# A change to a kernel

A Trainium2 kernel in Tile. Each change is traced through the code before it is run; then its result is given, and at the end why.

## The inputs

From the reference program:

~~~python
D_MODEL = 1024
BATCH = 1
SEQ = 256
DEPTH = 1
MEM_LEN = 256
MOBA_HEADS = 8
MOBA_HEAD_DIM = 64
MOBA_BLOCK = 256
MOBA_TOPK = 3
MOBA_Q_CHUNK = 32
RET_HEADS = 4
RET_QK_DIM = 128
RET_V_DIM = 128
RET_CHUNK = 128
ROPE_BASE = 10000.0
MEM_HEADS = 4
MEM_HEAD_DIM = 128
REL_BUCKETS = 32
REL_MAX_DIST = 2048
D_FF = 2816
CONV_WIDTH = 3
EPS = 1e-6
NEG_INF = -1e30
MOBA_W = MOBA_HEADS * MOBA_HEAD_DIM
RET_QK_W = RET_HEADS * RET_QK_DIM
RET_V_W = RET_HEADS * RET_V_DIM
MEM_W = MEM_HEADS * MEM_HEAD_DIM
IN_SIZES = (MOBA_W, MOBA_W, MOBA_W, RET_QK_W, RET_QK_W, RET_V_W, RET_V_W, MEM_W, D_MODEL, D_MODEL, D_MODEL)
IN_SPLIT_AT = tuple(int(s) for s in np.cumsum(IN_SIZES)[:-1])
D_IN = int(sum(IN_SIZES))
kernel_name = "hybrid_moba_retention_memory_block"
_drawn_inputs = setup_inputs
def setup_inputs(seed: int = 0) -> dict:
    key = jax.random.key(seed)
    ks = jax.random.split(key, 18)
    f32 = jnp.float32
    L = DEPTH
    def dense(k, shape, fan_in):
        return jax.random.normal(k, shape, f32) * fan_in ** -0.5
    def gain(k, shape):
        return 1.0 + 0.02 * jax.random.normal(k, shape, f32)
    return {
        "x": jax.random.normal(ks[0], (BATCH, SEQ, D_MODEL), f32),
        "mem": jax.random.normal(ks[1], (BATCH, MEM_LEN, D_MODEL), f32),
        "g_mix": gain(ks[2], (L, D_MODEL)),
        "w_in": dense(ks[3], (L, D_MODEL, D_IN), D_MODEL),
        "rel_bias": 0.5 * jax.random.normal(ks[4], (REL_BUCKETS, MOBA_HEADS), f32),
        "ret_gn_gain": gain(ks[5], (L, RET_V_W)),
        "g_mem": gain(ks[6], (L, D_MODEL)),
        "w_mem_kv": dense(ks[7], (L, D_MODEL, 2 * MEM_W), D_MODEL),
        "w_br_attn": dense(ks[8], (L, MOBA_W, D_MODEL), MOBA_W),
        "w_br_ret": dense(ks[9], (L, RET_V_W, D_MODEL), RET_V_W),
        "w_br_mem": dense(ks[10], (L, MEM_W, D_MODEL), MEM_W),
        "w_out": dense(ks[11], (L, D_MODEL, D_MODEL), D_MODEL),
        "g_ffn": gain(ks[12], (L, D_MODEL)),
        "w_up": dense(ks[13], (L, D_MODEL, 2 * D_FF), D_MODEL),
        "conv_w": dense(ks[14], (L, CONV_WIDTH, 2 * D_FF), CONV_WIDTH),
        "conv_b": 0.02 * jax.random.normal(ks[15], (L, 2 * D_FF), f32),
        "w_down": dense(ks[16], (L, D_FF, D_MODEL), D_FF),
        "g_final": gain(ks[17], (D_MODEL,)),
    }
def setup_inputs(seed=0):
    import zlib
    import numpy as np
    out = dict(_drawn_inputs(seed))
    spreads = {}
    factors = {'g_mix': 3.677,
     'ret_gn_gain': 7.899,
     'g_mem': 8.0,
     'g_ffn': 13.132,
     'conv_b': 12.597,
     'g_final': 8.229,
     'rel_bias': 2.822}
    for name, (base, spread) in spreads.items():
        noise = np.random.default_rng([zlib.crc32(name.encode()), seed]).standard_normal(out[name].shape)
        drawn = base * np.exp(spread * noise) if base else spread * noise
        out[name] = jnp.asarray(drawn.astype(out[name].dtype))
    for name, factor in factors.items():
        out[name] = (out[name] * factor).astype(out[name].dtype)
    return out
~~~

## The kernel

This version passes the check below.

~~~python
from collections import defaultdict
from contextlib import ExitStack
import numpy as np
import concourse.bass as bass
import concourse.tile as tile
from concourse import mybir
from concourse._compat import with_exitstack
FT = mybir.dt.float32
FR = mybir.dt.float32r
AF = mybir.ActivationFunctionType
OP = mybir.AluOpType
AX = mybir.AxisListType
P = 128
D = 1024
T = 256
KD = D // P
DFF = 2816
NF = DFF // P
EPS = 1e-6
NEG = -1e30
G_MEM, G_FFN, CONV_W, CONV_B = 0, 8, 16, 16 + 3 * 2 * NF
NPAR = CONV_B + 2 * NF
C_ID, C_COS, C_SIN, C_DEC, C_QIN, C_KOUT = 0, 128, 384, 640, 1152, 1664
NCONST = 1668
NREL = 384
NQ = 150
LA = 3
WARM = 16
PASSES = ((0, 0), (0, 1), (1, 0))
DEFER = 4
LAST = 3
@with_exitstack
def block_kernel(ctx, tc, w, xt, mt, par, cst, onehot, relb, gng, gfin, out):
    nc = tc.nc
    pool = lambda name, **k: ctx.enter_context(tc.tile_pool(name=name, bufs=1, **k))
    consts = pool("consts")
    rawp = pool("raw")
    wsp = pool("wsplit")
    act = pool("act")
    psp = pool("ps", space=bass.MemoryType.PSUM)
    dram = pool("dram", space=bass.MemoryType.DRAM)
    mixes = ExitStack()
    mix = mixes.enter_context(tc.tile_pool(name="mix", bufs=1))
    ctx.enter_context(tc.manual_schedule())
    def mm_ps():
        return psp.tile([P, 512], FT, name="mm", bufs=3)
    def s_ps():
        return psp.tile([P, 512], FT, name="sps", bufs=2)
    def t_ps():
        return psp.tile([P, 512], FT, name="tps", bufs=2)
    def y_ps():
        return psp.tile([P, 512], FT, name="yps", bufs=1)
    def raw8():
        return rawp.tile([P, 2048], FT, name="raw", bufs=4)
    def big8():
        return act.tile([P, 8 + 2048], FT, name="big8", bufs=2)
    def act16():
        return act.tile([P, 2, KD, T], FR, name="act16", bufs=2)
    def w2():
        return act.tile([P, 512], FT, name="w2", bufs=8)
    def qk_tile():
        return mix.tile([P, 4, T], FT, name="qk", bufs=2)
    def v_tile():
        return mix.tile([P, 2, 512], FT, name="vv", bufs=2)
    def yt_tile():
        return mix.tile([P, 2, 4, T], FR, name="yt", bufs=4)
    def kt(a):
        return a.rearrange("p (k t) -> p k t", t=T)
    def heads(a):
        return a.rearrange("p (h c) -> p h c", c=P)
    def bc2(a):
        return a[:, None, :].to_broadcast([P, 2, T])
    works = defaultdict(list)
    def at(p, fn, *args):
        works[p].append((fn, args))
    def tick():
        for fn, args in works.pop(count["used"] - 1, ()):
            fn(*args)
    raws, pieces = [], []
    count = {"used": 0}
    def load_ahead(n):
        while len(raws) < min(n, NQ // 2):
            raws.append(raw8())
            nc.sync.dma_start(raws[-1], w[len(raws) - 1])
    def piece_tiles():
        pieces.append((wsp.tile([P, 1024], FR, name="whi", bufs=4),
                       wsp.tile([P, 1024], FR, name="wlo", bufs=4)))
    def split_cols(q, a, b):
        hi, lo = pieces[q]
        r = raws[q // 2][:, 1024 * (q % 2) + a:1024 * (q % 2) + b]
        nc.scalar.copy(hi[:, a:b], r)
        nc.vector.tensor_tensor(out=lo[:, a:b], in0=r, in1=hi[:, a:b].bitcast(FT), op=OP.subtract)
    def piece():
        while len(pieces) < min(NQ, count["used"] + 1 + LA):
            q = len(pieces)
            load_ahead(q // 2 + 3)
            piece_tiles()
            split_cols(q, 0, 1024)
        count["used"] += 1
        return pieces[count["used"] - 1]
    def split_to(dst, s, src):
        nc.scalar.copy(dst[:, 0, s], src)
        nc.vector.tensor_tensor(out=dst[:, 1, s], in0=src, in1=dst[:, 0, s].bitcast(FT), op=OP.subtract)
    def proj_b(src, evac):
        ps = [mm_ps(), mm_ps()]
        for i in range(4):
            hi, lo = piece()
            for kk in range(2):
                k = 2 * i + kk
                wh, wl = hi[:, 512 * kk:512 * kk + 512], lo[:, 512 * kk:512 * kk + 512]
                for t in range(2):
                    xh, xl = src[:, 0, k, P * t:P * t + P], src[:, 1, k, P * t:P * t + P]
                    nc.tensor.matmul(ps[t], xh, wh, start=(k == 0), stop=False)
                    nc.tensor.matmul(ps[t], xl, wh, start=False, stop=False)
                    nc.tensor.matmul(ps[t], xh, wl, start=False, stop=(k == KD - 1))
            tick()
        for t in range(2):
            evac(t, ps[t])
    def unit(p, hi, lo, o, step, src, nk):
        order = [(k, a, b) for k in range(nk - 2) for a, b in PASSES]
        order += [(k, a, 0) for k in (nk - 2, nk - 1) for a in (0, 1)] + [(k, 0, 1) for k in (nk - 2, nk - 1)]
        for i, (k, a, b) in enumerate(order):
            wk = (hi, lo)[a][:, o + step * k:o + step * k + P]
            nc.tensor.matmul(p, wk, src[:, b, k], start=(i == 0), stop=(i == len(order) - 1))
    def proj_a(src, banks=1):
        ps = [mm_ps() for b in range(banks)]
        for f in range(2):
            hi, lo = piece()
            unit(ps[f % banks][:, T * f:T * f + T], hi, lo, 0, P, src, KD)
            tick()
        return kt(ps[0]) if banks == 1 else [kt(p)[:, f] for f, p in enumerate(ps)]
    def rsqrt(dst, ss, n, scale):
        v = act.tile([P, 2], FT, name="rs", bufs=3)
        nc.vector.tensor_scalar(v[:, :n], ss, scale, EPS, op0=OP.mult, op1=OP.add)
        nc.gpsimd.tensor_tensor(out=dst, in0=v[:, :n], in1=mhalf[:, :n], op=OP.pow)
    def squares(src, acc, i, scalar):
        v = src[:, 2 * i:2 * i + 2]
        sq = kt(w2()) if i else acc
        if scalar:
            nc.scalar.activation(sq, v, AF.Square)
        else:
            nc.gpsimd.tensor_tensor(out=sq, in0=v, in1=v, op=OP.mult)
        if i:
            nc.gpsimd.tensor_tensor(out=acc, in0=acc, in1=sq, op=OP.add)
        if i == 3:
            nc.gpsimd.tensor_tensor(out=acc[:, 0], in0=acc[:, 0], in1=acc[:, 1], op=OP.add)
    def gained(dst, k, src, g):
        nc.scalar.activation(dst[:, 0, k], src, AF.Copy, scale=g)
        nc.vector.scalar_tensor_tensor(dst[:, 1, k], src, g, dst[:, 0, k].bitcast(FT), op0=OP.mult, op1=OP.subtract)
    class Norm:
        def __init__(self, name, src, g, acc):
            self.src, self.g, self.acc = src, g, acc
            self.col = consts.tile([P, 2], FT, name=name + "r")
            self.row = consts.tile([P, T], FT, name=name + "b")
            self.out, self.tm = None, {}
        def factor_col(self):
            ps = t_ps()
            for t in range(2):
                nc.tensor.matmul(ps[:, t:t + 1], self.acc[:, 0, P * t:P * t + P], one, start=True, stop=True)
            rsqrt(self.col, ps[:, 0:2], 2, 1.0 / D)
        def factor_row(self):
            ps = t_ps()
            for t in range(2):
                nc.tensor.transpose(ps[:, P * t:P * t + P], self.col[:, t:t + 1].to_broadcast([P, P]), ident)
            nc.vector.tensor_copy(self.row, ps[:, :T])
        def scaled(self, i):
            self.tm[i] = kt(w2())
            nc.gpsimd.tensor_tensor(out=self.tm[i], in0=self.src[:, 2 * i:2 * i + 2], in1=bc2(self.row), op=OP.mult)
        def split(self, i):
            if i == 0:
                self.out = act16()
            tm = self.tm.pop(i)
            for f in range(2):
                k = 2 * i + f
                gained(self.out, k, tm[:, f], self.g[:, k:k + 1])
        def set(self, col, row, scaled, split):
            at(col, self.factor_col)
            at(row, self.factor_row)
            for i in range(4):
                at(scaled, self.scaled, i)
                at(split + i, self.split, i)
    xs = big8()
    xr = kt(xs[:, 8:])
    for i in range(2):
        raws.append(raw8())
    w0, w1 = raws
    for k in range(KD):
        if k < 2 or k % 2 == 0:
            a = 8 + T * k if k else 0
            b = 8 + T * (k + 1 if k < 2 else k + 2)
            nc.sync.dma_start(xs[:, a:b], xt[:, a:b])
        wk, a = (w0, w1)[k // 4], 512 * (k % 4)
        nc.sync.dma_start(wk[:, a:a + 512], w[k // 4, :, a:a + 512])
    ct = consts.tile([P, NCONST], FT, name="ct")
    ident = ct[:, C_ID:C_ID + P]
    pr = consts.tile([P, NPAR], FT, name="pr")
    raws.append(raw8())
    for a in (0, 1024):
        nc.sync.dma_start(raws[2][:, a:a + 1024], w[2, :, a:a + 1024])
    nc.sync.dma_start(ct[:, :P], cst[:, :P])
    nc.sync.dma_start(pr, par)
    ms = big8()
    mr = kt(ms[:, 8:])
    load_ahead(4)
    nc.sync.dma_start(ms[:, 8:], mt)
    rb_sb = consts.tile([32, 8], FT, name="rb_sb")
    nc.sync.dma_start(rb_sb, relb)
    oh_sb = w2()[:32, :NREL]
    nc.sync.dma_start(oh_sb, onehot)
    mhalf = consts.tile([P, 2], FT, name="mhalf")
    nc.vector.memset(mhalf, -0.5)
    one = consts.tile([P, 1], FT, name="one")
    nc.vector.memset(one, 1.0)
    zero = consts.tile([P, T], FR, name="zero")
    nc.vector.tensor_scalar(zero, mhalf[:, 0:1].to_broadcast([P, T]), 0.0, None, op0=OP.mult)
    nc.scalar.activation(act.tile([P, 2], FT, name="rs", bufs=3), mhalf, AF.Copy)
    wps = t_ps()
    for i in range(WARM):
        nc.tensor.matmul(wps[:, :T], zero[:, :P], zero, start=True, stop=True)
    xg = act16()
    nx = Norm("nx", xr, xs, kt(w2()))
    for k in range(KD):
        gained(xg, k, xr[:, k], xs[:, k:k + 1])
        if k % 2 == 0:
            piece_tiles()
        split_cols(k // 2, 512 * (k % 2), 512 * (k % 2) + 512)
        if k % 2 == 1:
            squares(xr, nx.acc, k // 2, k > 4)
    def plain_v(dst):
        return lambda t, ps: nc.scalar.copy(dst[:, t], ps)
    vr = v_tile()
    proj_b(xg, plain_v(vr))
    nx.set(4, 6, 6, 8)
    nm = Norm("nm", mr, pr[:, G_MEM:G_MEM + KD], kt(w2()))
    for i in range(4):
        at(10 + i // 2, squares, mr, nm.acc, i, True)
    nm.set(13, 14, 14, 16)
    hank = mix.tile([P, 8, 384], FT, name="hank")
    rel_d = dram.tile([8, NREL], FT, name="rel_d")
    tb = w2()[:8, :NREL]
    def rel_bias():
        ps = t_ps()
        nc.tensor.matmul(ps[:8, :NREL], rb_sb, oh_sb, start=True, stop=True)
        nc.vector.tensor_copy(tb, ps[:8, :NREL])
        nc.vector.memset(tb[:, :127], NEG)
    def rel_skew():
        base = rel_d[0:1, 0:1]
        for c0, n in ((0, 128), (128, 256)):
            nc.sync.dma_start(hank[:, :, c0:c0 + n],
                              bass.AP(tensor=base.tensor, offset=base.offset,
                                      ap=[[1, P], [NREL, 8], [1, n]]))
    at(7, rel_bias)
    at(9, nc.sync.dma_start, rel_d, tb)
    at(10, nc.sync.dma_start, ct[:, P:], cst[:, P:])
    at(12, rel_skew)
    qa, ka, va = qk_tile(), qk_tile(), v_tile()
    for dst in (qa, ka):
        for u in range(2):
            def late(d=dst[:, 2 * u:2 * u + 2], ps=proj_a(xg)):
                nc.vector.tensor_tensor(out=d, in0=ps, in1=bc2(nx.row), op=OP.mult)
            at(count["used"], late)
    xn = nx.out
    proj_b(xn, plain_v(va))
    ya = yt_tile()
    asc = 64 ** -0.5
    mo = {}
    halves = ((1, slice(0, 256)), (0, slice(256, 384)))
    def moba_s(h):
        f, pp = h // 2, slice(64 * (h % 2), 64 * (h % 2) + 64)
        sp = s_ps()
        nc.tensor.matmul(sp[:, 0:256], qa[pp, f, 128:256], ka[pp, f, :], start=True, stop=True)
        nc.tensor.matmul(sp[:, 256:384], qa[pp, f, 0:128], ka[pp, f, 0:128], start=True, stop=True)
        sb = w2()
        nc.vector.scalar_tensor_tensor(sb[:, :384], sp[:, :384], asc, hank[:, h, ::-1], op0=OP.mult, op1=OP.add)
        mx = act.tile([P, 2], FT, name="amx", bufs=2)
        for t, s in halves:
            nc.vector.tensor_reduce(out=mx[:, t:t + 1], in_=sb[:, s], axis=AX.X, op=OP.max, negate=True)
        mo["p", h] = sb, mx
    def moba_e(h):
        sb, mx = mo["p", h]
        sm = act.tile([P, 2], FT, name="asm", bufs=2)
        for t, s in halves:
            nc.scalar.activation(sb[:, s], sb[:, s], AF.Exp, bias=mx[:, t:t + 1], accum_out=sm[:, t:t + 1])
        mo["p", h] = sb, sm
    def moba_n(h):
        sb, sm = mo["p", h]
        ri = act.tile([P, 2], FT, name="ari", bufs=2)
        nc.vector.reciprocal(ri, sm)
        for t, s in halves:
            nc.vector.tensor_scalar(sb[:, s], sb[:, s], ri[:, t:t + 1], None, op0=OP.mult)
    def moba_t(h):
        sb, tp, pt = mo.pop(("p", h))[0], t_ps(), w2()
        nc.tensor.transpose(tp[:, 0:128], sb[:, 256:384], ident)
        nc.tensor.transpose(tp[:, 128:256], sb[:, 0:128], ident)
        nc.tensor.transpose(tp[:, 256:384], sb[:, 128:256], ident)
        nc.scalar.copy(pt[:, :384], tp[:, :384])
        mo["t", h] = pt
    def moba_v(f):
        if f % 2 == 0:
            mo["y"] = y_ps()
        o = T * (f % 2)
        for j, a in enumerate((0, 128)):
            for hh in range(2):
                h = 2 * f + hh
                src = mo["t", h][:, 0:256] if j == 0 else mo["t", h][:, 256:384]
                nc.tensor.matmul(mo["y"][64 * hh:64 * hh + 64, o + a:o + 256], va[:, j, 64 * h:64 * h + 64],
                                 src, start=(j == 0), stop=(j == 1))
    def moba_y(i):
        split_to(ya, slice(2 * i, 2 * i + 2), kt(mo["y"]))
    for f in range(4):
        b = 16 + 3 * f
        at(b + 5, moba_v, f)
        if f % 2 == 1:
            at(b + 6, moba_y, f // 2)
        for hh in range(2):
            at(b + hh + 3, moba_t, 2 * f + hh)
            at(b + hh + 2, moba_n, 2 * f + hh)
            at(b + hh + 1, moba_e, 2 * f + hh)
            at(b + hh, moba_s, 2 * f + hh)
    qm, km = yt_tile(), yt_tile()
    vm = act.tile([P, 8 + 2048], FR, name="big8", bufs=2)[:, 8:].rearrange("p (a m f) -> p a m f", a=2, m=2)
    for u in range(2):
        split_to(qm, slice(2 * u, 2 * u + 2), proj_a(xn))
    for u in range(2):
        split_to(km, slice(2 * u, 2 * u + 2), proj_a(nm.out))
    proj_b(nm.out, lambda t, ps: split_to(vm, t, ps))
    ym = yt_tile()
    msc = 128 ** -0.5
    me = {}
    def mem_s(h):
        sp, pm = s_ps(), kt(w2())
        for t in range(2):
            for i, (a, b) in enumerate(PASSES):
                nc.tensor.matmul(sp[:, T * t:T * t + T], qm[:, a, h, P * t:P * t + P], km[:, b, h],
                                 start=(i == 0), stop=(i == 2))
        mx, neg = [act.tile([P, 2], FT, name=n, bufs=2) for n in ("mmx", "mnm")]
        nc.vector.tensor_reduce(out=mx[:, :, None], in_=kt(sp), axis=AX.X, op=OP.max)
        nc.vector.tensor_scalar(neg, mx, -msc, None, op0=OP.mult)
        me["p", h] = pm, sp, neg
    def mem_e(h):
        pm, sp, neg = me["p", h]
        sm = act.tile([P, 2], FT, name="msm", bufs=2)
        for t in range(2):
            nc.scalar.activation(pm[:, t], sp[:, T * t:T * t + T], AF.Exp, bias=neg[:, t:t + 1],
                                 scale=msc, accum_out=sm[:, t:t + 1])
        me["p", h] = pm, sm
    def mem_n(h):
        pm, sm = me["p", h]
        ri = act.tile([P, 2], FT, name="mri", bufs=2)
        nc.vector.reciprocal(ri, sm)
        for t in range(2):
            nc.vector.tensor_scalar(pm[:, t], pm[:, t], ri[:, t:t + 1], None, op0=OP.mult)
    def mem_t(h):
        pm, tp = me.pop(("p", h))[0], t_ps()
        pt = act.tile([P, 2, 512], FR, name="pt", bufs=1)
        for m in range(2):
            for t in range(2):
                nc.tensor.transpose(tp[:, T * m + P * t:T * m + P * t + P], pm[:, t, P * m:P * m + P], ident)
        split_to(pt, slice(0, 512), tp)
        me["t", h] = pt
    def mem_v(h):
        if h % 2 == 0:
            me["y"] = y_ps()
        o = T * (h % 2)
        for m in range(2):
            for i, (a, b) in enumerate(PASSES):
                nc.tensor.matmul(me["y"][:, o:o + T], vm[:, a, m, P * h:P * h + P], me["t", h][:, b, T * m:T * m + T],
                                 start=(m == 0 and i == 0), stop=(m == 1 and i == 2))
    def mem_y(i):
        split_to(ym, slice(2 * i, 2 * i + 2), kt(me["y"]))
    for h in range(4):
        b = 30 + 3 * h
        at(b + 4, mem_v, h)
        if h % 2 == 1:
            at(b + 5, mem_y, h // 2)
        at(b + 3, mem_t, h)
        at(b + 2, mem_n, h)
        at(b + 1, mem_e, h)
        at(b, mem_s, h)
    cos, sin = ct[:, C_COS:C_COS + T], ct[:, C_SIN:C_SIN + T]
    gnb = mix.tile([P, 512], FT, name="gnb")
    at(30, nc.sync.dma_start, gnb, bass.AP(tensor=gng.tensor, offset=gng.offset, ap=[[0, P], [1, 512]]))
    qr, kr, gr = qk_tile(), qk_tile(), v_tile()
    for dst in (qr, kr):
        for u in range(2):
            ps = proj_a(xn)
            d, tmp = dst[:, 2 * u:2 * u + 2], kt(w2())
            nc.vector.tensor_tensor(out=d, in0=ps, in1=bc2(cos), op=OP.mult)
            for a, b in ((0, 64), (64, 0)):
                nc.vector.tensor_tensor(out=tmp[a:a + 64], in0=ps[b:b + 64],
                                        in1=sin[b:b + 64, None, :].to_broadcast([64, 2, T]), op=OP.mult)
            nc.gpsimd.tensor_tensor(out=d, in0=d, in1=tmp, op=OP.add)
    proj_b(xn, plain_v(gr))
    yr = yt_tile()
    dec = ct[:, C_DEC:C_DEC + 512]
    qin = ct[:, C_QIN:C_QIN + 512]
    re = {}
    def ret_k():
        re["k"] = act.tile([P, 4], FT, name="rk", bufs=1)
        nc.vector.tensor_scalar(re["k"], ct[:, C_KOUT:C_KOUT + 4], nx.col[:, 0:1], None, op0=OP.mult)
    def ret_x():
        sp, sd = s_ps(), w2()
        for h in range(4):
            nc.tensor.matmul(sp[:, P * h:P * h + P], kr[:, h, 0:P], qr[:, h, P:T], start=True, stop=True)
        for h in range(4):
            o = slice(P * h, P * h + P)
            nc.vector.scalar_tensor_tensor(sd[:, o], sp[:, o], re["k"][:, h:h + 1], qin[:, o], op0=OP.mult, op1=OP.mult)
        re["x"] = heads(sd)
    def ret_gate(t):
        re["g", t] = w2()
        nc.scalar.activation(re["g", t], gr[:, t], AF.Sigmoid)
    def ret_gain(t):
        nc.vector.tensor_mul(gr[:, t], gr[:, t], re.pop(("g", t)))
        nc.gpsimd.tensor_tensor(out=gr[:, t], in0=gr[:, t], in1=gnb, op=OP.mult)
    def ret_s(n):
        sp, c = s_ps(), slice(P * n, P * n + P)
        for h in range(4):
            nc.tensor.matmul(sp[:, P * h:P * h + P], kr[:, h, c], qr[:, h, c], start=True, stop=True)
        sd = w2()
        nc.vector.scalar_tensor_tensor(sd, sp, nx.col[:, n:n + 1], dec, op0=OP.mult, op1=OP.mult)
        re["sd", n] = heads(sd)
    def ret_y(n):
        yp, sd = y_ps(), re.pop(("sd", n))
        for h in range(4):
            o = slice(P * h, P * h + P)
            nc.tensor.matmul(yp[:, o], sd[:, h], vr[:, n, o], start=True, stop=(n == 0))
            if n == 1:
                nc.tensor.matmul(yp[:, o], re["x"][:, h], vr[:, 0, o], start=False, stop=True)
        bs = act.tile([P, 4, 6], FT, name="bs", bufs=1)
        mv = act.tile([P, 4, 2], FT, name="mv", bufs=1)
        rg = act.tile([P, 4], FT, name="rg", bufs=1)
        for h in range(4):
            nc.vector.bn_stats(bs[:, h], yp[:, P * h:P * h + P])
            nc.vector.bn_aggr(mv[:, h], bs[:, h])
        for i in range(2):
            rsqrt(rg[:, 2 * i:2 * i + 2], mv[:, 2 * i:2 * i + 2, 1], 2, 1.0)
        re["y", n] = yp, mv, rg
    def ret_n(n):
        yp, mv, rg = re.pop(("y", n))
        yn = heads(w2())
        for h in range(4):
            nc.vector.tensor_scalar(yn[:, h], yp[:, P * h:P * h + P], mv[:, h, 0:1], rg[:, h:h + 1],
                                    op0=OP.subtract, op1=OP.mult)
        nc.vector.tensor_mul(yn, yn, heads(gr[:, n]))
        re["n", n] = yn
    def ret_t(n):
        yn = re.pop(("n", n))
        if n == 0:
            re["t"] = [t_ps(), t_ps()]
        for h in range(4):
            o = T * (h % 2) + P * n
            nc.tensor.transpose(re["t"][h // 2][:, o:o + P], yn[:, h], ident)
    def ret_split(i):
        split_to(yr, slice(2 * i, 2 * i + 2), kt(re["t"][i]))
    for p, fn, *args in ((41, ret_k), (43, ret_gate, 0), (44, ret_gain, 0), (45, ret_s, 0),
                         (46, ret_gate, 1), (46, ret_y, 0), (47, ret_gain, 1), (48, ret_n, 0), (49, ret_s, 1), (50, ret_x),
                         (51, ret_t, 0), (51, ret_y, 1), (53, ret_n, 1), (55, ret_t, 1),
                         (56, ret_split, 0), (57, ret_split, 1)):
        at(p + 3, fn, *args)
    x2 = {}
    def load_x():
        x2["x"] = kt(raw8())
        nc.sync.dma_start(x2["x"], xt[:, 8:].rearrange("p (k t) -> p k t", t=T))
    at(70, load_x)
    mrg = kt(big8()[:, 8:])
    for bi, y in enumerate((ya, ym, yr)):
        for fp in range(4):
            z = proj_a(xn)
            hi, lo = piece()
            sg = kt(w2())
            nc.scalar.activation(sg, z, AF.Sigmoid)
            last = (bi, fp) == (2, 3)
            bps = [mm_ps() for f in range(1 + last)]
            for f in range(2):
                unit(bps[f * last][:, T * f:T * f + T], hi, lo, P * f, T, y, 4)
            bp = kt(bps[0])
            tick()
            m = mrg[:, 2 * fp:2 * fp + 2]
            if bi == 0:
                nc.vector.tensor_tensor(out=m, in0=bp, in1=sg, op=OP.mult)
            elif bi == 1:
                tm = kt(w2())
                nc.vector.tensor_tensor(out=tm, in0=bp, in1=sg, op=OP.mult)
                nc.gpsimd.tensor_tensor(out=m, in0=m, in1=tm, op=OP.add)
            else:
                if fp == 0:
                    mh = act16()
                tms = [w2()[:, :T] for f in range(2)]
                for f in range(2):
                    nc.vector.tensor_tensor(out=tms[f], in0=kt(bps[f * last])[:, f], in1=sg[:, f], op=OP.mult)
                    nc.vector.tensor_tensor(out=tms[f], in0=m[:, f], in1=tms[f], op=OP.add)
                for f in range(2):
                    split_to(mh, 2 * fp + f, tms[f])
    hg = act16()
    hT = kt(big8()[:, 8:])
    mixes.close()
    ffn = pool("ffn")
    nh = Norm("nh", hT, pr[:, G_FFN:G_FFN + KD], kt(w2()))
    for u in range(4):
        ps = proj_a(mh, 2)
        s = slice(2 * u, 2 * u + 2)
        for k in (2 * u, 2 * u + 1):
            nc.vector.tensor_tensor(out=hT[:, k], in0=ps[k % 2], in1=x2["x"][:, k], op=OP.add)
        for k in (2 * u, 2 * u + 1):
            gained(hg, k, hT[:, k], nh.g[:, k:k + 1])
        sq = nh.acc if u == 0 else kt(w2())
        nc.scalar.activation(sq, hT[:, s], AF.Square)
        if u:
            nc.vector.tensor_tensor(out=nh.acc, in0=nh.acc, in1=sq, op=OP.add)
        if u == 3:
            nc.vector.tensor_tensor(out=nh.acc[:, 0], in0=nh.acc[:, 0], in1=nh.acc[:, 1], op=OP.add)
    hN = ffn.tile([P, 2, D], FT, name="hN")
    def token_major(t, hf):
        tp = t_ps()
        for j in range(4):
            nc.tensor.transpose(tp[:, P * j:P * j + P], hT[:, 4 * hf + j, P * t:P * t + P], ident)
        nc.scalar.copy(hN[:, t, 512 * hf:512 * hf + 512], tp)
    U0 = 84
    nh.set(U0 + 1, U0 + 2, U0 + 2, U0 + 3)
    for i in range(4):
        at(U0 + 20 + 4 * i, token_major, i // 2, i % 2)
    gfb = ffn.tile([P, D], FT, name="gfb")
    nc.sync.dma_start(gfb, bass.AP(tensor=gfin.tensor, offset=gfin.offset, ap=[[0, P], [1, D]]))
    ah = ffn.tile([P, 2, NF, T], FR, name="ah")
    acs = {}
    def cw(i, f):
        return pr[:, CONV_W + i * 2 * NF + f:CONV_W + i * 2 * NF + f + 1]
    def conv(f, ps):
        acs[f] = ac = kt(w2())
        for i in range(2):
            c = f + NF * i
            nc.scalar.activation(ac[:, i], ps[:, i], AF.Identity, bias=pr[:, CONV_B + c:CONV_B + c + 1],
                                 scale=cw(2, c))
        for s in (1, 2):
            for i in range(2):
                c = f + NF * i
                nc.vector.scalar_tensor_tensor(ac[:, i, s:], ps[:, i, :T - s], cw(2 - s, c), ac[:, i, s:],
                                               op0=OP.mult, op1=OP.add)
    def gate(f):
        ac = acs[f]
        nc.scalar.activation(ac[:, 0], ac[:, 0], AF.Gelu)
        nc.vector.tensor_mul(ac[:, 0], ac[:, 0], ac[:, 1])
    def keep(f):
        split_to(ah, f, acs.pop(f)[:, 0])
    for f in range(NF):
        ps = proj_a(hg if f < DEFER else nh.out)
        p = count["used"]
        if f < DEFER:
            def late(ps=ps, f=f, us=kt(w2())):
                nc.vector.tensor_tensor(out=us, in0=ps, in1=bc2(nh.row), op=OP.mult)
                at(U0 + 7 + 10 * f, conv, f, us)
            at(p, late)
            p = U0 + 7 + 10 * f
        else:
            conv(f, ps)
        at(p + 1, gate, f)
        at(p + 2, keep, f)
    groups = [[(0, 512, t_ps()), (512, 1024, t_ps())],
              [(0, 512, s_ps()), (512, 768, y_ps()), (768, 1024, s_ps())]]
    def down(f, hi, lo, t, a, b, ps):
        xh, xl = ah[:, 0, f, P * t:P * t + P], ah[:, 1, f, P * t:P * t + P]
        p = ps[:, :b - a]
        nc.tensor.matmul(p, xh, hi[:, a:b], start=(f == 0), stop=False)
        nc.tensor.matmul(p, xl, hi[:, a:b], start=False, stop=False)
        nc.tensor.matmul(p, xh, lo[:, a:b], start=False, stop=(f == NF - 1))
    for f in range(NF - LAST):
        hi, lo = piece()
        for t in range(2):
            for g in groups[t]:
                down(f, hi, lo, t, *g)
        tick()
    ws = [piece() for _ in range(LAST)]
    assert not works
    outv = out.rearrange("(t p) d -> p t d", p=P)
    ros, sums = [], [[], []]
    def add(t, i):
        a, b, ps = groups[t][i]
        for j in range(LAST):
            down(NF - LAST + j, *ws[j], t, a, b, ps)
        hv = hN[:, t, a:b]
        nc.vector.tensor_tensor(out=hv, in0=ps[:, :b - a], in1=hv, op=OP.add)
    def square(t, i):
        a, b, ps = groups[t][i]
        ss = act.tile([P, 1], FT, name="oss", bufs=4)
        nc.scalar.activation(w2()[:, :b - a], hN[:, t, a:b], AF.Square, accum_out=ss)
        sums[t].append(ss)
    def gain(t):
        nc.gpsimd.tensor_tensor(out=hN[:, t, :512], in0=hN[:, t, :512], in1=gfb[:, :512], op=OP.mult)
    def mean(t, i):
        v = act.tile([P, 1], FT, name="osv", bufs=4)
        nc.vector.tensor_scalar(v, sums[t][i], 1.0 / D, sums[t][i - 1] if i else EPS, op0=OP.mult, op1=OP.add)
        sums[t][i] = v
    def factor(t):
        ros.append(act.tile([P, 1], FT, name="ro", bufs=2))
        nc.gpsimd.tensor_tensor(out=ros[t], in0=sums[t][-1], in1=mhalf[:, :1], op=OP.pow)
    def finish(t):
        nc.vector.scalar_tensor_tensor(hN[:, t, 512:], hN[:, t, 512:], ros[t], gfb[:, 512:], op0=OP.mult, op1=OP.mult)
        nc.scalar.activation(hN[:, t, :512], hN[:, t, :512], AF.Copy, scale=ros[t])
        nc.sync.dma_start(outv[:, t, 512:], hN[:, t, 512:])
        nc.scalar.dma_start(outv[:, t, :512], hN[:, t, :512])
    for i in range(2):
        add(0, i)
        square(0, i)
        mean(0, i)
        if i == 0:
            gain(0)
    factor(0)
    add(1, 0)
    finish(0)
    square(1, 0)
    gain(1)
    add(1, 1)
    square(1, 1)
    mean(1, 0)
    add(1, 2)
    square(1, 2)
    mean(1, 1)
    mean(1, 2)
    factor(1)
    finish(1)
def _constants():
    f = np.float32
    c = np.zeros((P, NCONST), f)
    c[:, C_ID:C_ID + P] = np.eye(P, dtype=f)
    half = 64
    inv = np.power(f(10000.0), -np.arange(half, dtype=f) / f(half)).astype(f)
    ang = (np.arange(T, dtype=f)[:, None] * inv).astype(f)
    cos, sin = np.cos(ang).astype(f).T, np.sin(ang).astype(f).T
    c[:half, C_COS:C_COS + T] = cos
    c[half:, C_COS:C_COS + T] = cos
    c[:half, C_SIN:C_SIN + T] = sin
    c[half:, C_SIN:C_SIN + T] = -sin
    lg = np.log1p(-np.power(2.0, -5.0 - np.arange(4)))
    i = np.arange(P)
    d = i[None, :] - i[:, None]
    ks = 128 ** -0.5
    for h in range(4):
        c[:, C_DEC + P * h:C_DEC + P * h + P] = np.where(d >= 0, np.exp(lg[h] * np.maximum(d, 0)), 0.0) * ks
        c[:, C_QIN + P * h:C_QIN + P * h + P] = np.exp(lg[h] * (i + 1.0))[None, :]
        c[:, C_KOUT + h] = np.exp(lg[h] * (P - 1.0 - i)) * ks
    dist = np.arange(NREL) - 127
    df = np.maximum(dist, 1).astype(f)
    large = 16 + (np.log(df / f(16)) / f(np.log(2048 / 16)) * f(16)).astype(np.int32)
    b = np.where(dist < 16, np.maximum(dist, 0), np.minimum(large, 31))
    onehot = (np.arange(32)[:, None] == b[None, :]).astype(f)
    return c, onehot
def _weights(i):
    q = []
    def cols(w, c0, n, step=128):
        for c in range(c0, c0 + n, step):
            b = w[:, c:c + step]
            q.append(b.reshape(-1, P, step).transpose(1, 0, 2).reshape(P, 1024))
    def rows(w, c0):
        for r in range(0, D, 256):
            q.append(w[r:r + 256, c0:c0 + 512].reshape(2, P, 512).transpose(1, 0, 2).reshape(P, 1024))
    wi, kv = i["w_in"][0], i["w_mem_kv"][0]
    rows(wi, 2560)
    cols(wi, 0, 512)
    cols(wi, 512, 512)
    rows(wi, 1024)
    cols(wi, 3584, 512)
    cols(kv, 0, 512)
    rows(kv, 512)
    cols(wi, 1536, 512)
    cols(wi, 2048, 512)
    rows(wi, 3072)
    for z, name in ((4096, "w_br_attn"), (6144, "w_br_mem"), (5120, "w_br_ret")):
        for fp in range(4):
            cols(wi, z + 256 * fp, 256)
            cols(i[name][0], 256 * fp, 256, 256)
    cols(i["w_out"][0], 0, D)
    up = i["w_up"][0]
    for f in range(NF):
        cols(up, P * f, P)
        cols(up, DFF + P * f, P)
    dn = i["w_down"][0]
    for f in range(NF):
        q.append(dn[P * f:P * f + P])
    a = np.empty((len(q) // 2, P, 2048), np.float32)
    for j, b in enumerate(q):
        a[j // 2, :, 1024 * (j % 2):1024 * (j % 2) + 1024] = b
    return a
def _perpart(v):
    return np.asarray(v).reshape(-1, P).T
def kernel(**inputs):
    import concourse.bacc as _bacc
    from concourse.bass_utils import run_bass_kernel_spmd as _run
    i = {k: np.asarray(v) for k, v in inputs.items()}
    cst, onehot = _constants()
    cw = i["conv_w"][0]
    par = np.concatenate([_perpart(i["g_mem"][0]), _perpart(i["g_ffn"][0]),
                          _perpart(cw[0]), _perpart(cw[1]), _perpart(cw[2]), _perpart(i["conv_b"][0])], axis=1)
    tr = lambda a: np.ascontiguousarray(a.T.reshape(KD, P, T).transpose(1, 0, 2))
    arrays = {
        "w": _weights(i),
        "xt": np.concatenate([_perpart(i["g_mix"][0]), tr(i["x"][0]).reshape(P, KD * T)], axis=1),
        "mt": tr(i["mem"][0]).reshape(P, KD * T),
        "par": par, "cst": cst, "onehot": onehot, "relb": i["rel_bias"],
        "gng": i["ret_gn_gain"][0], "gfin": i["g_final"],
    }
    arrays = {k: np.ascontiguousarray(v) for k, v in arrays.items()}
    nc = _bacc.Bacc("TRN2", target_bir_lowering=False, num_devices=1)
    args = {k: nc.dram_tensor(f"in_{k}", a.shape, mybir.dt.from_np(a.dtype), kind="ExternalInput").ap()
            for k, a in arrays.items()}
    args["out"] = nc.dram_tensor("out_dram", (T, D), FT, kind="ExternalOutput").ap()
    with tile.TileContext(nc) as tc:
        block_kernel(tc, **args)
    r = _run(nc, [{f"in_{k}": a for k, a in arrays.items()}], core_ids=[0])
    return r.results[0]["out_dram"].reshape(1, T, D)
~~~

## The check

Each version is built for the chip and then run in the instruction-level simulator with its race detector on. The run must end, and the outputs must be finite and agree with the reference within bounds. A version can fail by a data race, a semaphore race, a deadlock, NaN or inf, wrong values, a read of memory that it has not written, or a refusal by the build. The simulator fills memory that was never written with NaN and refuses most reads of bytes that still belong to an earlier tile. Tile gives a tile its slot at its first write; tiles of one tag take their slots in the order in which the code first writes them, while other ready work may be reordered; a deadlock over slots is found when the kernel is built.

## Change 1, to the kernel above

~~~diff
--- before.py
+++ after.py
@@ -234,7 +234,7 @@
     nm = Norm("nm", mr, pr[:, G_MEM:G_MEM + KD], kt(w2()))
     for i in range(4):
         at(10 + i // 2, squares, mr, nm.acc, i, True)
-    nm.set(13, 14, 14, 16)
+    nm.set(13, 14, 14, 18)
     hank = mix.tile([P, 8, 384], FT, name="hank")
     rel_d = dram.tile([8, NREL], FT, name="rel_d")
     tb = w2()[:8, :NREL]
@@ -265,14 +265,18 @@
     asc = 64 ** -0.5
     mo = {}
     halves = ((1, slice(0, 256)), (0, slice(256, 384)))
-    def moba_s(h):
-        f, pp = h // 2, slice(64 * (h % 2), 64 * (h % 2) + 64)
-        sp = s_ps()
-        nc.tensor.matmul(sp[:, 0:256], qa[pp, f, 128:256], ka[pp, f, :], start=True, stop=True)
-        nc.tensor.matmul(sp[:, 256:384], qa[pp, f, 0:128], ka[pp, f, 0:128], start=True, stop=True)
-        sb = w2()
+    def moba_s(i):
+        mo["s"] = sps = [s_ps(), s_ps(), t_ps(), t_ps()]
+        for f in range(2):
+            for q, k, o in ((slice(128, 256), 256, 0), (slice(0, 128), 128, 256)):
+                for hh in range(2):
+                    pp = slice(64 * hh, 64 * hh + 64)
+                    nc.tensor.matmul(sps[2 * f + hh][:, o:o + k], qa[pp, 2 * i + f, q], ka[pp, 2 * i + f, :k],
+                                     start=True, stop=True)
+    def moba_b(h):
+        sp, sb = mo["s"][h % 4], w2()
         nc.vector.scalar_tensor_tensor(sb[:, :384], sp[:, :384], asc, hank[:, h, ::-1], op0=OP.mult, op1=OP.add)
-        mx = act.tile([P, 2], FT, name="amx", bufs=2)
+        mx = act.tile([P, 2], FT, name="amx", bufs=4)
         for t, s in halves:
             nc.vector.tensor_reduce(out=mx[:, t:t + 1], in_=sb[:, s], axis=AX.X, op=OP.max, negate=True)
         mo["p", h] = sb, mx
@@ -295,28 +299,28 @@
         nc.tensor.transpose(tp[:, 256:384], sb[:, 128:256], ident)
         nc.scalar.copy(pt[:, :384], tp[:, :384])
         mo["t", h] = pt
-    def moba_v(f):
-        if f % 2 == 0:
-            mo["y"] = y_ps()
-        o = T * (f % 2)
-        for j, a in enumerate((0, 128)):
-            for hh in range(2):
-                h = 2 * f + hh
-                src = mo["t", h][:, 0:256] if j == 0 else mo["t", h][:, 256:384]
-                nc.tensor.matmul(mo["y"][64 * hh:64 * hh + 64, o + a:o + 256], va[:, j, 64 * h:64 * h + 64],
-                                 src, start=(j == 0), stop=(j == 1))
+    def moba_v(i):
+        mo["y"] = y_ps()
+        for f in range(2):
+            o = T * f
+            for j, a in enumerate((0, 128)):
+                for hh in range(2):
+                    h = 4 * i + 2 * f + hh
+                    src = mo["t", h][:, 0:256] if j == 0 else mo["t", h][:, 256:384]
+                    nc.tensor.matmul(mo["y"][64 * hh:64 * hh + 64, o + a:o + 256], va[:, j, 64 * h:64 * h + 64],
+                                     src, start=(j == 0), stop=(j == 1))
     def moba_y(i):
         split_to(ya, slice(2 * i, 2 * i + 2), kt(mo["y"]))
-    for f in range(4):
-        b = 16 + 3 * f
-        at(b + 5, moba_v, f)
-        if f % 2 == 1:
-            at(b + 6, moba_y, f // 2)
-        for hh in range(2):
-            at(b + hh + 3, moba_t, 2 * f + hh)
-            at(b + hh + 2, moba_n, 2 * f + hh)
-            at(b + hh + 1, moba_e, 2 * f + hh)
-            at(b + hh, moba_s, 2 * f + hh)
+    for i in range(2):
+        b = 16 + 8 * i
+        at(b, moba_s, i)
+        at(b + 8, moba_v, i)
+        at(b + 9, moba_y, i)
+        for j in range(4):
+            at(b + 4 + j, moba_t, 4 * i + j)
+            at(b + 2 + j, moba_n, 4 * i + j)
+            at(b + 1 + j, moba_e, 4 * i + j)
+            at(b + j // 2, moba_b, 4 * i + j)
     qm, km = yt_tile(), yt_tile()
     vm = act.tile([P, 8 + 2048], FR, name="big8", bufs=2)[:, 8:].rearrange("p (a m f) -> p a m f", a=2, m=2)
     for u in range(2):
~~~

### Trace

1. Hunks in order.
   - `nm.set(13, 14, 14, 16)` becomes `nm.set(13, 14, 14, 18)`. This moves the four `split` calls that fill `nm.out` (tag act16) and free four w2 tiles.
   - `moba_s` now takes a half index `i` and fills four score banks, two of tag sps and two of tps.
   - `moba_b(h)` is new. It takes a bank from `mo["s"]`, writes a w2 tile and writes `amx`, whose bufs go from 2 to 4.
   - `moba_v(i)` fills one yps bank for four heads.
   - The schedule loop is rewritten: s, b, e, n, t, v and y run over two halves, at b = 16 and 24.

2. The tick numbers come first. `tick()` pops `count["used"] - 1`, and `piece()` raises `used` before the unit's matmuls run.
   - `proj_b(xg, plain_v(vr))` uses pieces 0–3.
   - `qa` takes 4–7 and `ka` takes 8–11.
   - `proj_b(xn, plain_v(va))` takes 12–15.
   - `qm` is two `proj_a(xn)` calls of two pieces each, so 16–19.
   - `km` then uses 20–23, and the `vm` projection 24–27.
   - `_weights` agrees: `cols(kv, 0, 512)` adds pieces 20–23.
   - Tick n therefore runs after the matmuls of piece n.

3. Does the new split time still come before the readers of `nm.out`? `set` does `at(split + i, self.split, i)`, so the splits run at ticks 18, 19, 20 and 21.
   - Split 0 runs `self.out = act16()`, so the Python object exists when `proj_a(nm.out)` is evaluated after tick 19.
   - Split i writes `k = 2 * i + f`: tick 18 writes k = 0, 1 and tick 19 writes k = 2, 3. Tick 20 would write 4, 5 and tick 21 would write 6, 7.

4. The first reader is `split_to(km, slice(2 * u, 2 * u + 2), proj_a(nm.out))` with u = 0.
   - `proj_a` calls `piece()` (index 20), then `unit(..., src, KD)`, and only afterwards `tick()`.
   - In `unit`, `order` covers k = 0..5 under three passes and then `(nk - 2, nk - 1)`, so k = 0..7 all occur in this one unit.
   - Its matmuls read `src[:, b, k]` for k = 4..7, which nothing has written when piece 20 is traced.
   - Tick 20 follows that unit and writes k = 4, 5. Piece 21 then still reads k = 6, 7 too early, and tick 21 writes those last.
   - With the old value 16 the splits ran at ticks 16–19, all before piece 20. The shift by two breaks this.

5. What lies in those bytes? Tag act16 has bufs=2, and the tiles in order of first write are `xg`, `nx.out` and `nm.out`.
   - `nx.out` is still read by later `proj_a(xn)` calls, so `nm.out` takes the slot of `xg`, whose last reader is piece 11.
   - The slot is granted at tick 18 by the write to k = 0. Columns k = 4..7 of both the hi and lo halves still hold `xg`'s bytes, not yet rewritten under the new tile.
   - Could a dependency hold the matmul back until tick 20's write? Tile derives read-after-write edges from accesses already traced. A later write only becomes a write-after-read behind the matmul, so no line rescues it. The result is a read of bytes that still belong to an earlier tile.

6. Order within the new ticks.
   - Tick 16: s(0), b(0), b(1).
   - Tick 17: e(0), b(2), b(3).
   - Tick 18: n(0), e(1).
   - Tick 20: t(0), n(2), e(3).
   - Tick 21: t(1), n(3).
   - Ticks 22 and 23: t(2), t(3).
   - Tick 24: v(0), s(1), b(4), b(5).
   - Each stage of a head comes after its predecessor, and `mo["s"]` is replaced at 24, after b(3) at 17.

7. Score banks. Head h = 4i + 2f + hh goes to `sps[2 * f + hh]`, which is h % 4, matching `mo["s"][h % 4]`.
   - The two row groups, partitions 0–63 and 64–127, now alternate on the tensor queue. The Trainium skill, on PSUM, warns that different row tiles may not write one bank at the same time. Here hh = 0 and hh = 1 always have separate tiles, so that hazard does not arise.
   - The tps tiles of `moba_s(0)` are last read by b(2) and b(3) at 17, and t(0) wants one at 20. At 24 the slots come back from t(2) and t(3), whose copies are already issued. No cycle forms.

8. Is w2 (8 slots) exceeded? Four `tm` tiles from tick 14 plus b(0)–b(3) make exactly 8 at tick 17. Tick 18's split 0 frees one before anything else asks. At tick 20 three `tm` are gone, and `pt` makes six. At 24, v(0) releases the four `pt` tiles before b(4) writes. The limit holds.

9. `amx` holds four live statistics with bufs=4. `asm` sees n(h) before e(h+1) in each tick. In `moba_v`, f = 1's `start=True` clears bits only after f = 0's group has ended, and the two hh groups sit in different quadrants. The sums are sound.

10. Forecast. The regrouped attention work holds up on slots, banks and order. The one fault is certain on every schedule: the unit of piece 20 reads `nm.out` columns 4..7, while their writers are placed at ticks 20 and 21, after it. The run should stop there, on a read of bytes not written for this tile, before any wrong value can reach the output.

Verdict before the run: it reads memory that it has not written, or goes out of bounds (chance of passing: 3 in 100).

### Result

The version read memory that it had not written, or went out of bounds.

~~~text
RuntimeError: Attempt to read data for sbuf tensor act16_779 (id: 116) accessed memory that's potentially conflicting with
  - act16_133 (line 58, id: 20)
~~~

## Trying a fix

Steps 4 and 5 found it: `act16_779` (id 116) is likely `nm.out`, and `act16_133` (line 58, id 20) likely `xg`, whose slot it takes. All four splits must be traced before piece 20; with consecutive ticks, 16 is the latest start.

~~~diff
--- before.py
+++ after.py
@@ -235,5 +235,5 @@
     for i in range(4):
         at(10 + i // 2, squares, mr, nm.acc, i, True)
-    nm.set(13, 14, 14, 18)
+    nm.set(13, 14, 14, 16)
     hank = mix.tile([P, 8, 384], FT, name="hank")
     rel_d = dram.tile([8, NREL], FT, name="rel_d")
~~~

The splits run at ticks 16 to 19, so k = 0..7 of `nm.out` are written before piece 20. Split 0 and split 1 each free a w2 tile ahead of that tick's `moba_b` calls, so tick 17 ends with two `tm` and four `sb` tiles, six of eight. The regrouped attention stays whole. What remains is a fault in its PSUM banks or order that the early stop hid; the recount of ticks 16 to 34 finds none. Chance of passing: 90 in 100.

The patched version passed the check.

The run confirms that a start of 16 removes the read: every column of `nm.out` is written before piece 20. The patch cures the fault. It gives up the later splits, one line of the change, and keeps the regrouped attention, which now ran to its end and agreed with the reference. The fault in PSUM banks or order that the try says remains was only a possibility; this run showed none. The run does not measure the count of six w2 tiles at tick 17, and the patched version was not run on a chip.

## Why change 1 failed

The rule is the check's refusal of a read of bytes that still belong to an earlier tile. A matmul's reads wait only for writes traced before it. Before the change the start of 16 alone protected these lines.

A chip would be harmed (not run): the late split is ordered only behind the matmul, so heads 0 and 1 of `km` would be computed partly from `xg` values.

The trace in hindsight. The forecast was right. Step 4 decided it, and step 5 named the slot's earlier owner.

Step 9 is false in "`amx` holds four live statistics with bufs=4". The change sets bufs=4, as step 1 says, but counted in the order of the code, four is wrong. b(0) and b(1) come at tick 16, then tick 17 has e(0) before b(2) and b(3), so in that order at most three are live; bufs=4 is enough. The finding does not depend on it.

The failing version reached the simulator, so the build found no deadlock over slots. Its stop left the bank and order checks of steps 6, 7 and 9 largely untested; the patched version ran those lines through and passed.

To carry over. When a producer scheduled in per-piece ticks is moved later, compare the tick of each part's write with the first unit that reads that part: here a unit reads every k before its own tick runs, so all the splits must lie at earlier ticks.
